# A change to a kernel

A Trainium2 kernel in Tile. Each change is traced through the code before it is run; then its result is given, and at the end why.

## The inputs

From the reference program:

~~~python
D_MODEL = 1024
BATCH = 1
SEQ = 256
DEPTH = 1
DEC_BATCH = 8
DEC_SEQ = 4
PAST_LEN = 1024
PAGE_SIZE = 128
CONV_DIM = 1024
CONV_WIDTH = 3
HEAD_DIM = 64
N_SLOTS = 8
GROUPS = ((128, 1), (512, 4), (2048, 16))
N_GROUPS = 3
ATTN_DIM = N_GROUPS * N_SLOTS * HEAD_DIM
ATTN_OUT = N_SLOTS * HEAD_DIM
Q_BLOCK = 128
PROJ_COLS = 3 * CONV_DIM + 3 * ATTN_DIM + 2 * D_MODEL
PEER_HEADS = 8
PEER_NKEYS = 128
PEER_EXPERTS = PEER_NKEYS * PEER_NKEYS
PEER_QDIM = 256
PEER_HALF = PEER_QDIM // 2
PEER_TOPK = 16
PEER_CHUNK = 256
EPS = 1e-6
kernel_name = 'hybrid_conv_dilated_attn_peer_step'
_drawn_inputs = setup_inputs
def setup_inputs(seed: int = 0) -> dict:
    key = jax.random.key(seed)
    ks = jax.random.split(key, 20)
    def nrm(k, shape, scale):
        return jax.random.normal(k, shape, jnp.float32) * scale
    def kvbuf(k, win):
        return nrm(k, (DEPTH, DEC_BATCH, min(win, PAST_LEN), 2, N_SLOTS, HEAD_DIM), 1.0)
    return {
        'x_prompt': nrm(ks[0], (BATCH, SEQ, D_MODEL), 1.0),
        'x_sample': nrm(ks[1], (DEC_BATCH, DEC_SEQ, D_MODEL), 1.0),
        'cache_kv_w128': kvbuf(ks[2], GROUPS[0][0]),
        'cache_kv_w512': kvbuf(ks[3], GROUPS[1][0]),
        'cache_kv_w2048': kvbuf(ks[4], GROUPS[2][0]),
        'state_conv': nrm(ks[5], (DEPTH, DEC_BATCH, CONV_WIDTH - 1, CONV_DIM), 1.0),
        'norm1_g': 1.0 + nrm(ks[6], (DEPTH, D_MODEL), 0.02),
        'w_in': nrm(ks[7], (DEPTH, D_MODEL, PROJ_COLS), D_MODEL ** -0.5),
        'conv_w': nrm(ks[8], (DEPTH, CONV_WIDTH, CONV_DIM), CONV_WIDTH ** -0.5),
        'w_out_a': nrm(ks[9], (DEPTH, CONV_DIM, D_MODEL), CONV_DIM ** -0.5),
        'w_out_b': nrm(ks[10], (DEPTH, ATTN_OUT, D_MODEL), ATTN_OUT ** -0.5),
        'w_o': nrm(ks[11], (DEPTH, D_MODEL, D_MODEL), D_MODEL ** -0.5),
        'norm2_g': 1.0 + nrm(ks[12], (DEPTH, D_MODEL), 0.02),
        'peer_wq': nrm(ks[13], (DEPTH, D_MODEL, PEER_HEADS * PEER_QDIM), D_MODEL ** -0.5),
        'peer_keys': nrm(ks[14], (DEPTH, 2, PEER_HEADS, PEER_NKEYS, PEER_HALF), PEER_HALF ** -0.5),
        'peer_u': nrm(ks[15], (DEPTH, PEER_EXPERTS, D_MODEL), D_MODEL ** -0.5),
        'peer_v': nrm(ks[16], (DEPTH, PEER_EXPERTS, D_MODEL), 0.3),
        'final_g': 1.0 + nrm(ks[17], (D_MODEL,), 0.02),
    }
def setup_inputs(seed=0):
    import zlib
    import numpy as np
    out = dict(_drawn_inputs(seed))
    spreads = {}
    factors = {'norm2_g': 2.813, 'final_g': 2.85}
    for name, (base, spread) in spreads.items():
        noise = np.random.default_rng([zlib.crc32(name.encode()), seed]).standard_normal(out[name].shape)
        drawn = base * np.exp(spread * noise) if base else spread * noise
        out[name] = __import__('jax').numpy.asarray(drawn.astype(out[name].dtype))
    for name, factor in factors.items():
        out[name] = (out[name] * factor).astype(out[name].dtype)
    return out
~~~

## The kernel

This version passes the check below. Parts that the changes do not touch are left out, as marked.

~~~python
from contextlib import ExitStack
import numpy as np
import concourse.bass as bass
import concourse.tile as tile
from concourse import bacc as _bacc
from concourse import mybir
from concourse.bass_utils import run_bass_kernel_spmd
F32 = mybir.dt.float32
F32R = mybir.dt.float32r
F16 = mybir.dt.float16
I32 = mybir.dt.int32
U32 = mybir.dt.uint32
AF = mybir.ActivationFunctionType
OP = mybir.AluOpType
AX = mybir.AxisListType
P = 128
D = 1024
NT = 288
NP = 256
NS = 32
KT = 8
SLOTS = 8
HD = 64
GROUPS = ((128, 1), (512, 4), (2048, 16))
PAST = 1024
EPS = 1e-6
HEADS = 8
TOPK = 16
NEXP = 16384
BIG = 1.0e30
CHUNK_G = (0, 1, 1, 1, 1, 2, 2)
SLOPES = [2.0 ** (-(s + 1)) for s in range(SLOTS)]
B_Q, B_K, B_V, B_CONV, B_AG, B_BG, B_WQ, B_U, B_VT = (
    0, 12, 24, 36, 60, 76, 96, 112, 240)
B_WO = 88
N_BLOCKS = 368
GT = 4
GSCALE = 16384.0
class Banks:
    def __init__(self, pool, tag, n, w=512):
        self.pool, self.tag, self.n, self.w, self.free, self.made, self.back = pool, tag, n, w, n, 0, 0
    def get(self):
        assert self.free > 0, self.tag
        self.free -= 1
        self.made += 1
        return self.pool.tile([P, self.w], F32, tag=self.tag, name=f"{self.tag}{self.made}", bufs=self.n)
    def put(self, n=1, later=False):
        if later:
            self.back += n
        else:
            self.free += n
    def tick(self):
        self.free += self.back
        self.back = 0
def emit(ctx, tc, a):
    nc = tc.nc
    V, S, T, G, SY = nc.vector, nc.scalar, nc.tensor, nc.gpsimd, nc.sync
    ctx.enter_context(tc.manual_schedule())
    cp = ctx.enter_context(tc.tile_pool(name="cp", bufs=1))
    wp = ctx.enter_context(tc.tile_pool(name="wp", bufs=1))
    ps = ctx.enter_context(tc.tile_pool(name="ps", bufs=1, space=bass.MemoryType.PSUM))
    acc = Banks(ps, "acc", 2)
    psb = ExitStack()
    bg = Banks(psb.enter_context(tc.tile_pool(name="psb", bufs=1, space=bass.MemoryType.PSUM)), "bg", 6)
    cst = cp.tile([P, 49], F32, name="cst")
    ident = cp.tile([P, P], F32, tag="id", name="ident")
    sum4, iota16, eps = cst[:, 0:32], cst[:, 32:48], cst[:, 48:49]
    p2 = ctx.enter_context(tc.tile_pool(name="p2", bufs=1))
    raws, halves = {}, {}
    loaded, split = [0], [0]
    RAW, SPLIT = 4, 3
    pool_lo = set(range(B_WQ + 5, B_U + 48, 2))
    def load_to(n):
        while loaded[0] < min(n, N_BLOCKS):
            i = loaded[0]
            raws[i] = wp.tile([P, D], F32, tag="raw", name=f"raw{i}", bufs=RAW)
            SY.dma_start(raws[i], a["wpack"][i])
            loaded[0] += 1
    def split_next():
        i = split[0]
        load_to(i + 1)
        hi = wp.tile([P, D], F32R, tag="whi", name=f"whi{i}", bufs=SPLIT)
        lo = wp.tile([P, D], F32R, tag="wlo", name=f"wlo{i}", bufs=SPLIT)
        raw = raws.pop(i)
        S.copy(hi, raw)
        (G if i in pool_lo else V).tensor_sub(lo, raw, hi.bitcast(F32))
        halves[i] = (hi, lo)
        split[0] += 1
        load_to(i + 1 + RAW)
    def split_ahead(b):
        while split[0] < N_BLOCKS and split[0] < b + SPLIT:
            split_next()
    def weights(b):
        split_ahead(b)
        return halves.pop(b)
    def mm3(out, w, x, first, last):
        (wh, wl), (xh, xl) = w, x
        T.matmul(out, wh, xh, start=first, stop=False)
        T.matmul(out, wh, xl, start=False, stop=False)
        T.matmul(out, wl, xh, start=False, stop=last)
    class Flow:
        def __init__(self):
            self.gens, self.pools = [], [bg]
        def add(self, g, every=1, after=0):
            self.gens.append([g, every, after, None])
        def step(self):
# ... lines 107 to 120 left out
        def drain(self):
            n = 0
            while self.gens:
                self.step()
                n += 1
                assert n < 10000, [(e[0].__name__, e[0].gi_frame.f_lineno, e[0].gi_frame.f_locals.get('s'), e[0].gi_frame.f_locals.get('st')) for e in self.gens] + [(x.tag, x.free) for x in self.pools]
            return n
    flow = Flow()
    def square_by(t, r, v):
        if t.shape[1] == 1:
            V.scalar_tensor_tensor(t, r, r, v, op0=OP.mult, op1=OP.mult)
        else:
            V.tensor_mul(t, r, r)
            V.tensor_mul(t, t, v)
    def rstd(pool, ss, name):
        w, n = ss.shape
        v, r, t = (pool.tile([P, n], F32, tag=f"rs_{c}", name=f"{name}_{c}", bufs=2)[:w] for c in "vrt")
        V.tensor_scalar(v, ss, 1.0 / D, EPS, op0=OP.mult, op1=OP.add)
        S.activation(t, ss, AF.Sqrt, bias=eps[:w], scale=1.0 / D)
        V.reciprocal(r, t)
        square_by(t, r, v)
        V.scalar_tensor_tensor(r, t, -3.0, r, op0=OP.add, op1=OP.mult)
        square_by(t, r, v)
        V.tensor_scalar(t, t, -12.0, 1.0 / 16.0, op0=OP.add, op1=OP.mult)
        V.tensor_mul(r, r, t)
        return r
    copies = []
    for g, (wb, step) in enumerate(((128, 124), (512, 254), (1024, 255))):
        for b in range(8):
            for r in range(0, wb - 4, step):
                copies.append((g, b, r, step))
    copies.sort(key=lambda c: (-c[0], c[1], c[2]))
    ncopied = [0]
    def copy_some(n):
        for _ in range(n):
            if ncopied[0] < len(copies):
                g, b, r, step = copies[ncopied[0]]
                SY.dma_start(a[f"kvs{g}"][b, r:r + step, :], a[f"cache{g}"][b, 4 + r:4 + r + step, :])
                ncopied[0] += 1
    x2d = a["x2_spill"]
    px = ctx.enter_context(tc.tile_pool(name="px", bufs=1))
    bias = px.tile([P, KT * NT], F32, tag="x", name="bias")
    ca = ExitStack()
    pa = ca.enter_context(tc.tile_pool(name="pa", bufs=1, side="right"))
    if True:
        with ExitStack() as c1:
            hH = p2.tile([P, KT, NT], F32R, tag="hi", name="hH")
            xf = p2.tile([P, KT, NT], F32, tag="lo", name="xf")
            uxH = pa.tile([P, KT, NT], F32R, tag="hi", name="uxH")
            uxL = pa.tile([P, KT, NT], F32R, tag="lo", name="uxL")
            ss = cp.tile([P, 3], F32, name="n1s")
            p1 = c1.enter_context(tc.tile_pool(name="p1", bufs=1))
            qT = p1.tile([P, 12, NT], F32, tag="qk", name="qT", bufs=2)
            kT = p1.tile([P, 12, NT], F32, tag="qk", name="kT", bufs=2)
            vn = p1.tile([P, 2, 1536], F32, tag="vn", name="vn")
            vs = p1.tile([96, 512], F32, name="vs")
            oT = p1.tile([P, 4, NT], F32, tag="oT", name="oT")
            biasP, biasS = bias[:, 0:1152], bias[:, 1152:2240]
            convw = p1.tile([P, 8, 3], F32, name="convw")
            stT = p1.tile([P, 8, 8, 2], F32, name="stT")
            cvo = p1.tile([P, 8, 18], F32, name="cvo")
            ones = p1.tile([P, P], F32, name="ones")
            g1T = p1.tile([P, KT], F32, name="g1T")
# ... lines 184 to 189 left out
            G.dma_start(cst, a["consts"][:, 128:177])
            G.dma_start(ident, a["consts"][:, 0:128])
            load_to(RAW)
            S.activation(ss[:1, 0:1], ones[:1, 0:1], AF.Sqrt)
            heat = bg.get()
            for _ in range(20):
                T.matmul(heat[:, :P], ones, ones, start=True, stop=True)
            bg.put()
            split_next()
            for k in range(KT):
                S.activation(uxH[:, k, :], xf[:, k, :], AF.Copy, scale=g1T[:, k:k + 1])
                V.scalar_tensor_tensor(uxL[:, k, :], xf[:, k, :], g1T[:, k:k + 1], uxH[:, k, :].bitcast(F32),
                                       op0=OP.mult, op1=OP.subtract)
            V.memset(bias[:, 1152:1153], 0.0)
            split_next()
            split_next()
            G.dma_start(biasS, a["biasS"])
            G.dma_start(biasP, a["biasP"])
            G.dma_start(convw, a["conv_wT"])
            G.dma_start(stT.rearrange("p a b c -> p a (b c)"), a["stateT"])
            wk = c1.enter_context(tc.tile_pool(name="wk", bufs=2))
            sc_t = Banks(wk, "sc", 3)
            pt_t = Banks(wk, "pt", 2)
            flow.pools += [sc_t, pt_t]
            clk = [0]
            xin = [(uxH, uxL)]
            def proj(b, banks=acc):
                w = weights(b)
                xH, xL = xin[0]
                clk[0] = b
                o = banks.get()
                for k in range(KT):
                    if k == KT // 2:
                        flow.step()
                    s = slice(k * P, (k + 1) * P)
                    if b:
                        mm3(o[:, :NT], (w[0][:, s], w[1][:, s]), (xH[:, k, :], xL[:, k, :]), k == 0, k == KT - 1)
                        continue
                    T.matmul(o[:, :NT], w[0][:, s], xH[:, k, :], start=k == 0, stop=False)
                    T.matmul(o[:, :NT], w[0][:, s], xL[:, k, :], start=False, stop=False)
                for k in range(0 if b else KT):
                    s = slice(k * P, (k + 1) * P)
                    T.matmul(o[:, :NT], w[1][:, s], xH[:, k, :], start=False, stop=k == KT - 1)
                return o[:, :NT]
            kvt = {}
            kv_n = [0]
            KV = 2
            def kv_load(n):
                while kv_n[0] < min(n, 28):
                    i = kv_n[0]
                    st, ch = divmod(i % 14, 7)
                    if i < 14 and i % 4 >= 2:
                        kvt[i] = pa.tile([P, KT * NT], F32, tag=("hi", "lo")[i % 2], name=f"kv{i}")[:, :2048]
                    else:
                        kvt[i] = wk.tile([P, 2048], F32, tag="kv", name=f"kv{i}", bufs=KV)
                    G.dma_start(kvt[i], a["kc" if i < 14 else "vc"][st, ch])
                    kv_n[0] += 1
            def softmax(t, n, name):
                m = wk.tile([P, 1], F32, tag="sm_m", name=f"{name}_m", bufs=4)
                l = wk.tile([P, 1], F32, tag="sm_l", name=f"{name}_l", bufs=4)
                V.reduce_max(m, t[:, :n], axis=AX.X)
                V.tensor_scalar_mul(m, m, -0.125)
                yield
                S.activation(t[:, :n], t[:, :n], AF.Exp, bias=m, scale=0.125, accum_out=l)
                yield
                V.reciprocal(l, l)
                V.tensor_scalar_mul(t[:, :n], t[:, :n], l)
                yield
            def attn_prompt(t, s):
                pr, hf = divmod(s, 2)
                rows = slice(64 * hf, 64 * hf + 64)
                nk = t + 1
                nb, w = 3 * nk, nk * P
                n = nb * P
                off = 0 if t == 0 else 384
                yield lambda: bg.free >= (nk if vdone[0] else nk + 1) and sc_t.free >= 1
                sc_t.free -= 1
                pb = [bg.get() for _ in range(nk)]
                for g in range(3):
                    dst = pb[0][:, g * w:(g + 1) * w] if t == 0 or g < 2 else pb[1][:, :w]
                    T.matmul(dst, qT[rows, g * 4 + pr, t * P:(t + 1) * P], kT[rows, g * 4 + pr, 0:w],
                             start=True, stop=True)
                yield
                sc = wk.tile([P, 1024], F32, tag="sc", name=f"sc{t}_{s}", bufs=sc_t.n)
                n1 = n if t == 0 else 512
                V.scalar_tensor_tensor(sc[:, :n1], biasP[:, off:off + n1], -8.0 * SLOPES[s], pb[0][:, :n1],
                                       op0=OP.mult, op1=OP.add)
                if t:
                    V.scalar_tensor_tensor(sc[:, 512:768], biasP[:, off + 512:off + 768], -8.0 * SLOPES[s],
                                           pb[1][:, :256], op0=OP.mult, op1=OP.add)
                bg.put(nk, later=True)
                yield from softmax(sc, n, f"pp{t}_{s}")
                yield lambda: bg.free >= nk and pt_t.free >= 1 and vdone[0]
                pt_t.free -= 1
                pt = wk.tile([P, 8, P], F32, tag="pt", name=f"pt{t}_{s}", bufs=pt_t.n)
                tbs = []
                for j0 in range(0, nb, 4):
                    j1 = min(nb, j0 + 4)
                    tb = bg.get()
                    tbs.append((tb, j0, j1))
                    for j in range(j0, j1):
                        T.transpose(tb[:, (j - j0) * P:(j - j0 + 1) * P], sc[:, j * P:(j + 1) * P], ident)
                sc_t.put(1, later=True)
                yield
                for tb, j0, j1 in tbs:
                    S.copy(pt[:, j0:j1, :].rearrange("p a b -> p (a b)"), tb[:, :(j1 - j0) * P])
                    bg.put(1, later=True)
                yield lambda: bg.free >= 1 and vdone[0]
                o = bg.get()
                for j in range(nb):
                    g, kb = divmod(j, nk)
                    T.matmul(o[rows, :P], vn[:, kb, g * 512 + s * HD:g * 512 + (s + 1) * HD], pt[:, j, :],
                             start=j == 0, stop=j == nb - 1)
                pt_t.put(1, later=True)
                yield
                V.tensor_copy(oT[rows, pr, t * P:(t + 1) * P], o[rows, :P])
                punits[0] += 1
                bg.put(1, later=True)
            sps = {}
            def sample_scores():
                for st in range(2):
                    qbd = []
                    for g in range(3):
                        qb = wk.tile([P, 4, 4, SLOTS, 4], F32, tag=f"qbd{g}", name=f"qbd{st}_{g}", bufs=1)
                        V.memset(qb, 0.0)
                        for pr in range(4):
                            for hf in range(2):
                                rows = slice(64 * hf, 64 * hf + 64)
                                c0 = NP + st * 16
                                V.tensor_copy(qb[rows, pr, :, 2 * pr + hf, :],
                                              qT[rows, g * 4 + pr, c0:c0 + 16].rearrange("p (b t) -> p b t", b=4))
                        qbd.append(qb)
                    yield lambda: bg.free >= 2
                    pb = [bg.get(), bg.get()]
                    for ch in range(7):
                        i = st * 7 + ch
                        kv_load(i + 1)
                        yield lambda: clk[0] >= 12 + 2 * i
                        kc = kvt.pop(i).rearrange("p (a b c) -> p a b c", a=4, b=4)
                        g = CHUNK_G[ch]
                        dst = pb[ch // 4][:, (ch % 4) * P:(ch % 4 + 1) * P]
                        for pr in range(4):
                            for b in range(4):
                                T.matmul(dst[32 * b:32 * b + 32, :], qbd[g][:, pr, b].rearrange("p s t -> p (s t)"),
                                         kc[:, pr, b, :], start=pr == 0, stop=pr == 3, tile_position=(0, 32 * b))
                        kv_load(min(i + 5, 14) if i < 12 else i + 3)
                        yield
                    while not kdone[0]:
                        yield
                    for g in range(3):
                        for pr in range(4):
                            for b in range(4):
                                T.matmul(pb[1][32 * b:32 * b + 32, 384 + 32 * g:416 + 32 * g],
                                         qbd[g][:, pr, b].rearrange("p s t -> p (s t)"), kT[:, g * 4 + pr, NP:NT],
                                         start=pr == 0, stop=pr == 3, tile_position=(0, 32 * b))
                    sps[st] = pb
                    yield
            def sample_rest(st):
                while st not in sps:
                    yield
                yield lambda: sc_t.free >= 1
                sc_t.free -= 1
                pb = sps[st]
                sc = wk.tile([P, 1024], F32, tag="sc", name=f"scS{st}", bufs=sc_t.n)
                V.tensor_add(sc[:, 0:512], pb[0], biasS[:, 0:512])
                V.tensor_add(sc[:, 512:896], pb[1][:, 0:384], biasS[:, 512:896])
                V.tensor_add(sc[:, 896:992], pb[1][:, 384:480], biasS[:, 896 + 96 * st:992 + 96 * st])
                bg.put(2, later=True)
                yield
                yield from softmax(sc, 992, f"ss{st}")
                while 1 not in sps or not vdone[0] or pv_next[0] < st and ch_next[0] < 4:
                    yield
                yield lambda: bg.free >= 3 and pt_t.free >= 1
                pt_t.free -= 1
                pt = wk.tile([P, 8, P], F32, tag="pt", name=f"ptS{st}", bufs=pt_t.n)
                ptn = wk.tile([96, P], F32, tag="ptn", name=f"ptn{st}", bufs=2)
                tbs = [bg.get() for _ in range(3)]
                for j in range(7):
                    T.transpose(tbs[j // 4][:, (j % 4) * P:(j % 4 + 1) * P], sc[:, j * P:(j + 1) * P], ident)
                T.transpose(tbs[2][:96, :P], sc[:, 896:992], ident)
                sc_t.put(1, later=True)
                yield
                S.copy(pt[:, 0:4, :].rearrange("p a b -> p (a b)"), tbs[0])
                S.copy(pt[:, 4:7, :].rearrange("p a b -> p (a b)"), tbs[1][:, :384])
                S.copy(ptn, tbs[2][:96, :P])
                bg.put(3, later=True)
                while pv_next[0] < st:
                    yield
                yield lambda: bg.free >= 1
                o = bg.get()
                for ch in range(7):
                    i = 14 + st * 7 + ch
                    kv_load(i + 1)
                    yield lambda: clk[0] >= 14 + 2 * i
                    vc = kvt.pop(i).rearrange("p (a b) -> p a b", a=4)
                    for b in range(4):
                        T.matmul(o[32 * b:32 * b + 32, :], pt[:, ch, 32 * b:32 * b + 32], vc[:, b, :],
                                 start=ch == 0, stop=False, tile_position=(0, 32 * b))
                    kv_load(i + 1 + KV)
                    ch_next[0] = ch
                    yield
                pv_next[0] += 1
                pt_t.put(1, later=True)
                for b in range(4):
                    T.matmul(o[32 * b:32 * b + 32, :], ptn[:, 32 * b:32 * b + 32], vs,
                             start=False, stop=True, tile_position=(0, 32 * b))
                yield lambda: sc_t.free >= 1
                sc_t.free -= 1
                on = wk.tile([P, 1024], F32, tag="sc", name=f"on{st}", bufs=sc_t.n)
                V.tensor_copy(on[:, :512], o)
                bg.put(1, later=True)
                yield lambda: bg.free >= 1
                tb = bg.get()
                for pr in range(4):
                    T.transpose(tb[:, pr * P:(pr + 1) * P], on[:, pr * P:(pr + 1) * P], ident)
                sc_t.put(1, later=True)
                yield
                for pr in range(4):
                    for hf in range(2):
                        rows = slice(64 * hf, 64 * hf + 64)
                        c0 = NP + st * 16
                        src = tb[rows, pr * P:(pr + 1) * P].rearrange("p (b s t) -> p b s t", b=4, s=8)
                        V.tensor_copy(oT[rows, pr, c0:c0 + 16].rearrange("p (b t) -> p b t", b=4),
                                      src[:, :, 2 * pr + hf, :])
                bg.put(1, later=True)
                sdone.add(st)
            kdone, vdone, sdone, pv_next, ch_next, punits = [False], [False], set(), [0], [0], [0]
            kv_load(2)
            diag = wk.tile([P, NT], F32, tag="t", name="diag", bufs=5)
            rrow = wk.tile([P, NT], F32, tag="t", name="rrow", bufs=5)
            ssum = wk.tile([P, NT], F32, tag="t", name="ssum", bufs=5)
            for k in range(KT):
                q = wk.tile([P, NT], F32, tag="t", name=f"sq{k}", bufs=5) if k else ssum
                S.activation(q, xf[:, k, :], AF.Square)
                if k:
                    V.tensor_add(ssum, ssum, q)
            hL = p2.tile([P, KT, NT], F32R, tag="lo", name="hL")
            def normalise():
                for k in range(0, KT, 2):
                    ks = slice(k, k + 2)
                    x = wk.tile([P, 1024], F32, tag="sc", name=f"xs{k}", bufs=sc_t.n)[:, :2 * NT]
                    x = x.rearrange("p (k c) -> p k c", k=2)
                    V.tensor_add(x, uxH[:, ks].bitcast(F32), uxL[:, ks].bitcast(F32))
                    yield
                    V.tensor_mul(x, x, rrow[:, None].broadcast_to([P, 2, NT]))
                    S.copy(hH[:, ks], x)
                    yield
                    V.tensor_sub(hL[:, ks], x, hH[:, ks].bitcast(F32))
                    yield
            early = []
            for i in range(12):
                o = proj(B_Q + i, bg if i < 3 else acc)
                if i < 3:
                    early.append(o)
                    if i < 2:
                        continue
                    b = bg.get()
                    for t in range(3):
                        w = P if t < 2 else NS
                        T.matmul(b[:w, t:t + 1], ssum[:, t * P:t * P + w], ones[:, 0:1], start=True, stop=True)
                    V.tensor_copy(ss[:, 0:2], b[:, 0:2])
                    V.tensor_copy(ss[:NS, 2:3], b[:NS, 2:3])
                    bg.put()
                    rs = rstd(cp, ss, "n1")
                    for t in range(3):
                        w = P if t < 2 else NS
                        V.tensor_scalar_mul(diag[:w, t * P:t * P + w], ident[:w, :w], rs[:w, t:t + 1])
                    continue
                if i == 3:
                    b = bg.get()
                    for t in range(3):
                        w = P if t < 2 else NS
                        T.matmul(b[:, t * P:t * P + w], ones[:w], diag[:w, t * P:t * P + w], start=True, stop=True)
                    S.copy(rrow, b[:, :NT])
                    bg.put()
                    flow.add(normalise())
                    for j, x in enumerate(early):
                        V.tensor_mul(qT[:, j, :], x, rrow)
                        bg.put()
                V.tensor_mul(qT[:, i, :], o, rrow)
                acc.put()
            flow.drain()
            xin[0] = (hH, hL)
            kv_load(4)
            flow.add(sample_scores())
            for i in range(12):
                flow.step()
                S.copy(kT[:, i, :], proj(B_K + i))
                acc.put()
            kdone[0] = True
            S.dma_start(a["kT_out"], kT)
            def v_nat(g, vt):
                prev = None
                for t in range(4):
                    if prev is not None:
                        pb, pt_, w = prev
                        dst = vn[:, pt_, g * 512:(g + 1) * 512] if pt_ < 2 else vs[32 * g:32 * g + 32, :]
                        S.copy(dst, pb[:w, :])
                        bg.put(1, later=True)
                        S.dma_start(a["v_out"][pt_ * P:pt_ * P + w, g * 512:(g + 1) * 512], dst)
                    if t < 3:
                        yield lambda: bg.free >= 1
                        b = bg.get()
                        w = P if t < 2 else NS
                        for i in range(4):
                            T.transpose(b[:w, i * P:(i + 1) * P], vt[i][:, t * P:t * P + w], ident)
                        prev = (b, t, w)
                        if t == 2:
                            vcount[0] += 1
                            yield
                if g == 2:
                    vdone[0] = True
            oH = p1.tile([P, 4, NT], F32R, name="oH")
            oL = p1.tile([P, 4, NT], F32R, name="oL")
            def split_o():
                yield lambda: punits[0] == 16
                S.copy(oH[:, :, :NP], oT[:, :, :NP])
                yield
                V.tensor_sub(oL[:, :, :NP], oT[:, :, :NP], oH[:, :, :NP].bitcast(F32))
                yield lambda: len(sdone) == 2
                S.copy(oH[:, :, NP:], oT[:, :, NP:])
                V.tensor_sub(oL[:, :, NP:], oT[:, :, NP:], oH[:, :, NP:].bitcast(F32))
            def prompt_all():
                units = [(0, s) for s in range(8)] + [(1, s) for s in range(8)]
                for u in units:
                    flow.add(attn_prompt(*u))
                    yield
                    yield
            flow.add(sample_rest(0))
            flow.add(sample_rest(1))
            flow.add(prompt_all())
            flow.add(split_o())
            vcount = [0]
            for g in range(3):
                vt = []
                for i in range(4):
                    flow.step()
                    while i >= 1 and vcount[0] < g:
                        flow.step()
                    v = wk.tile([P, NT], F32, tag="t", name=f"vt{g}_{i}", bufs=5)
                    S.copy(v, proj(B_V + g * 4 + i))
                    acc.put()
                    vt.append(v)
                flow.gens.insert(0, [v_nat(g, vt), 1, 0, None])
            while any(i in kvt for i in range(12)):
                flow.step()
            zH = pa.tile([P, KT, NT], F32R, tag="hi", name="zH")
            zL = pa.tile([P, KT, NT], F32R, tag="lo", name="zL")
            def conv(c):
                flow.step()
                cc = proj(B_CONV + 3 * c)
                cs = wk.tile([P, NT], F32, tag="t", name=f"cs{c}", bufs=5)
                S.copy(cs, cc)
                acc.put()
                flow.step()
                hh = proj(B_CONV + 3 * c + 1)
                ep = wk.tile([P, 2 + NP], F32, tag="ep", name=f"ep{c}", bufs=1)
                es = wk.tile([P, 8, 6], F32, tag="es", name=f"es{c}", bufs=1)
# ... lines 548 to 555 left out
                y = wk.tile([P, NT], F32, tag="t", name=f"cy{c}", bufs=5)
# ... lines 557 to 559 left out
                for i in (1, 2):
                    V.scalar_tensor_tensor(yp, ep[:, i:i + NP], convw[:, c, i:i + 1], yp, op0=OP.mult, op1=OP.add)
                    V.scalar_tensor_tensor(ysm, es[:, :, i:i + 4], convw[:, c, i:i + 1], ysm, op0=OP.mult, op1=OP.add)
                V.tensor_copy(cvo[:, c, 0:2], ep[:, NP:NP + 2])
                V.tensor_copy(cvo[:, c, 2:18].rearrange("p (b t) -> p b t", b=8), es[:, :, 4:6])
                V.tensor_mul(y, y, bb)
                acc.put()
                S.copy(zH[:, c, :], y)
                V.tensor_sub(zL[:, c, :], y, zH[:, c, :].bitcast(F32))
            for c in range(8):
# ... lines 570 to 572 left out
            mix = p1.tile([P, KT, NT], F32, tag="mix", name="mix")
            def gate_a(c, e):
                V.scalar_tensor_tensor(mix[:, c, :], e, 1.0, mix[:, c, :], op0=OP.add, op1=OP.mult)
                yield
            for c in range(8):
                flow.step()
                w = weights(B_AG + 2 * c)
                clk[0] = B_AG + 2 * c
                o = acc.get()
                for k in range(KT):
                    if k == KT // 2:
                        flow.step()
                    s = slice(k * P, (k + 1) * P)
                    mm3(o[:, :NT], (w[0][:, s], w[1][:, s]), (zH[:, k, :], zL[:, k, :]), k == 0, k == KT - 1)
                S.activation(mix[:, c, :], o[:, :NT], AF.Copy, scale=0.5)
# ... lines 588 to 590 left out
                e = wk.tile([P, NT], F32, tag="t", name=f"ga{c}", bufs=5)
                S.activation(e, gp, AF.Tanh, scale=0.5)
                acc.put()
                flow.add(gate_a(c, e))
            clk[0] = B_BG
            flow.drain()
            x2T = px.tile([P, KT, NT], F32, tag="x", name="x2T")
            G.dma_start(x2T, a["xT"])
            mixH = pa.tile([P, KT, NT], F32R, tag="hi", name="mixH")
            mixL = pa.tile([P, KT, NT], F32R, tag="lo", name="mixL")
            def gate_b(c, e, yb):
                V.scalar_tensor_tensor(e, e, 1.0, yb, op0=OP.add, op1=OP.mult)
                V.tensor_add(mix[:, c, :], mix[:, c, :], e)
                yield
                S.copy(mixH[:, c, :], mix[:, c, :])
                V.tensor_sub(mixL[:, c, :], mix[:, c, :], mixH[:, c, :].bitcast(F32))
            for c in range(0, 8, 2):
# ... lines 608 to 610 left out
                for f in range(2):
# ... lines 612 to 615 left out
                    yb = wk.tile([P, NT], F32, tag="t", name=f"yb{c}_{f}", bufs=5)
# ... lines 617 to 619 left out
                for f in range(2):
                    flow.step()
                    gp = proj(B_BG + 3 * (c // 2) + 1 + f)
                    e = wk.tile([P, NT], F32, tag="t", name=f"gb{c}_{f}", bufs=5)
# ... lines 624 to 631 left out
    ps2 = ctx.enter_context(tc.tile_pool(name="ps2", bufs=1, space=bass.MemoryType.PSUM))
    bg = Banks(ps2, "bh", 2)
    wide = Banks(ps2, "wide", 2, 1024)
    kp = ctx.enter_context(tc.tile_pool(name="kp", bufs=1))
    h2rep = kp.tile([P, D], F32, name="h2rep")
    ct2 = ExitStack()
    pt2 = ct2.enter_context(tc.tile_pool(name="pt2", bufs=1))
    g2T = pt2.tile([P, KT], F32, name="g2T")
    G.dma_start(g2T, a["g2T"])
    g2n = pt2.tile([P, D], F32, name="g2n")
    G.dma_start(g2n, a["g2n"])
    u2H = pt2.tile([P, KT, NT], F32R, name="u2H")
    u2L = pt2.tile([P, KT, NT], F32R, name="u2L")
    ssum = pt2.tile([P, NT], F32, name="ssum")
    ones = pt2.tile([P, P], F32, name="ones2")
    diag = pt2.tile([P, NP], F32, name="diag2")
    rrow = pt2.tile([P, NP], F32, name="rrow2")
    ss4 = pt2.tile([P, 4, NS], F32, name="ss4")
    xs4 = pt2.tile([P, KT, 4, NS], F32, name="xs4")
    x2 = [pt2.tile([P, D], F32, name=f"x2_{t}") for t in range(3)]
    uH = p2.tile([P, KT, NT], F32R, tag="hi", name="h2H")[:, :, :NP]
    uL = p2.tile([P, KT, NT], F32R, tag="lo", name="h2L")[:, :, :NP]
    V.memset(ones, 1.0)
    for c in range(8):
# ... lines 656 to 665 left out
        q = pt2.tile([P, NT], F32, tag="sq2", name=f"sq2_{c}", bufs=2) if c else ssum
# ... lines 667 to 671 left out
    def norm2():
# ... lines 673 to 678 left out
        ss = pt2.tile([P, 3], F32, name="n2s")
# ... lines 680 to 691 left out
        for k in range(0, KT, 2):
            h = pt2.tile([P, 2, NP], F32, tag="h2t", name=f"h2t{k}", bufs=2)
# ... lines 694 to 713 left out
    eidx = kp.tile([P, 32], I32, name="eidx")
    gateS = kp.tile([P, 32], F32, name="gateS")
    idxT = kp.tile([P, NP // GT, 2, GT], F16, name="idxT")
    gaT = kp.tile([P, NP // GT, 2, GT], F16, name="gaT")
    iotaR = kp.tile([P, P, 2], F16, name="iotaR")
# ... lines 719 to 722 left out
    tk = ct.enter_context(tc.tile_pool(name="tk", bufs=1, side="right"))
    keys = tk.tile([P, 16, P], F32, name="keys")
    G.dma_start(keys, a["keysT"])
    qh = tk.tile([P, 16, NT], F32, name="qh")
    scores = [tk.tile([P, 16, P], F32, tag="s", name=f"s_p{t}", bufs=2) for t in range(2)]
    scored = [0]
    def topk(s, nh, name, outs, ready):
        v = tk.tile([P, 8, 2, TOPK], F32, tag="v", name=f"{name}_v", bufs=2)
        ix = tk.tile([P, 8, 2, TOPK], U32, tag="ix", name=f"{name}_ix", bufs=2)
        ixf = tk.tile([P, 8, 2, TOPK], F32, tag="ixf", name=f"{name}_ixf", bufs=1)
        def top16(rows, cost):
            for src, vv, ii in rows:
                V.max(vv[:, 0:8], src)
# ... lines 736 to 753 left out
        cand = tk.tile([P, 8, TOPK, TOPK], F32, tag="cand", name=f"{name}_c", bufs=1)
# ... lines 755 to 760 left out
        sv = tk.tile([P, 8, TOPK], F32, tag="sv", name=f"{name}_sv", bufs=1)
        pos = tk.tile([P, 8, TOPK], U32, tag="pos", name=f"{name}_pos", bufs=1)
# ... lines 763 to 765 left out
        pa_ = tk.tile([P, 2, 8, TOPK], U32, tag="pab", name=f"{name}_pab", bufs=1)
        pf = tk.tile([P, 2, 8, TOPK], F32, tag="pf", name=f"{name}_pf", bufs=1)
# ... lines 768 to 771 left out
        ex = tk.tile([P, 8, TOPK], F32, tag="ex", name=f"{name}_ex", bufs=1)
# ... lines 773 to 775 left out
        for f in range(2):
            for h0 in range(0, nh, 4):
                hn = min(nh, h0 + 4) - h0
                hs = slice(h0, h0 + hn)
                eq = tk.tile([P, 4, TOPK, TOPK], F32, tag="eq", name=f"{name}_eq{f}_{h0}", bufs=1)
# ... lines 781 to 788 left out
        l = tk.tile([P, 8], F32, tag="l", name=f"{name}_l", bufs=1)
# ... lines 790 to 794 left out
    def topk_all():
        for t in range(2):
            r = [tk.tile([P, 8, TOPK], F32, tag=f"r{i}", name=f"r{t}_{i}", bufs=1) for i in range(3)]
# ... lines 798 to 804 left out
            gs = tk.tile([P, P], F32, tag="gs", name=f"gs{t}", bufs=1)
# ... lines 806 to 811 left out
        s = tk.tile([P, 16, P], F32, tag="s", name="s_smp", bufs=2)
# ... lines 813 to 820 left out
        i1s = tk.tile([P, 2, TOPK], F32, name="i1s")
        i2s = tk.tile([P, 2, TOPK], F32, name="i2s")
        yield from topk(s, 2, "ts", (i1s, i2s, gateS.rearrange("p (h k) -> p h k", h=2)), lambda h: True)
        V.scalar_tensor_tensor(i1s, i1s, 128.0, i2s, op0=OP.mult, op1=OP.add)
# ... lines 825 to 828 left out
    def topk_some(x):
        budget[0] = min(budget[0], 1.0) + x
        while budget[0] > 0 and not done[0]:
            r = next(gen, 0)
            if r == 0:
                done[0] = True
            elif r is None:
                return
            else:
                budget[0] -= r
    def key_scores(j0):
        for t in range(2):
            b = bg.get()
            for j in range(4):
                T.matmul(b[:, j * P:(j + 1) * P], qh[:, j0 + j, t * P:(t + 1) * P], keys[:, j0 + j, :],
                         start=True, stop=True)
            S.activation(scores[t][:, j0:j0 + 4, :].rearrange("p a b -> p (a b)"), b, AF.Copy, scale=r2[0][:, t:t + 1])
            bg.put()
        scored[0] = j0 + 4
# ... lines 848 to 868 left out
        g, dst = gated[0], act[i // 64][:, i % 64, :]
# ... lines 870 to 877 left out
    def place_new(u, full):
        tt = slice(u * 8, u * 8 + 8)
        f = full.rearrange("p (t i) -> p i t", t=8)
        for c in range(2):
            n = min(max(held[0] - 64 * c, 0), 64)
            if n < 64:
                S.activation(act[c][:, n:, tt], f[:, 64 * c + n:64 * c + 64, :], AF.Copy, scale=1.0 / GSCALE)
    def place_held(u, full):
        tt = slice(u * 8, u * 8 + 8)
        f = full.rearrange("p (t i) -> p i t", t=8)
        for c in range(2):
            n = min(max(held[0] - 64 * c, 0), 64)
            if n:
                sl = act[c][:, :n, tt]
                V.scalar_tensor_tensor(sl, f[:, 64 * c:64 * c + n, :], 1.0 / GSCALE, sl, op0=OP.mult, op1=OP.mult)
        wide.put()
        gated[0] = u * 8 + 8
    def gates():
        def hot(u):
            z = u % 3
            e = hots[:, 0:z + 2:z + 1].rearrange("p f (q i t) -> p f q i t", q=2, t=2)
            w = (hots[:, 6:8].rearrange("p a b -> p (a b)") if z == 2 else wgts[:, z]).rearrange(
                "p (f q i t) -> p f q i t", f=2, q=2, t=2)
            sh = [P, 2, 2, P, 2]
            V.tensor_tensor(e, iotaR[:, None, None].broadcast_to(sh),
                            idxT[:, u].rearrange("p f (q o t) -> p f q o t", o=1, t=2).broadcast_to(sh), op=OP.is_equal)
            V.tensor_tensor(w, e[:, 0:1].broadcast_to(sh),
                            gaT[:, u].rearrange("p f (q o t) -> p f q o t", o=1, t=2).broadcast_to(sh), op=OP.mult)
            return e, w
# ... lines 907 to 926 left out
    def gate_some(i):
        n = 3 + NP // GT
        while stepped[0] < min(n, (i - first[0]) * n / (124 - first[0])):
            assert next(gg, 1) is None
            stepped[0] += 1
# ... lines 932 to 935 left out
    pact0 = ctx.enter_context(tc.tile_pool(name="pact0", bufs=1))
    act[0] = pact0.tile([P, 64, NP], F32, name="act0")
    for i in range(128):
        if not done[0]:
            topk_some(1.6 if i % 2 else 2.4)
        elif gg is None:
            ct.close()
            pact1 = ra.enter_context(tc.tile_pool(name="pact1", bufs=1, side="right"))
            act[1] = pact1.tile([P, 64, NP], F32, name="act1")
            oh = coh.enter_context(tc.tile_pool(name="oh", bufs=1))
            wgts = oh.tile([P, 2, 1024], F16, name="wgts")
            hots = px.tile([P, 8, 512], F16, tag="x", name="hots")
# ... lines 948 to 970 left out
    p3 = ctx.enter_context(tc.tile_pool(name="p3", bufs=1))
    vacc = [wide.get() for _ in range(2)]
    wsp = {}
    aa = px.tile([P, 2, 2, 2 * NP], F32R, tag="x", name="aa")
    def split_w(i):
        if i >= P or i in wsp:
            return
        src = act[i // 64][:, i % 64:i % 64 + 2, :].rearrange("p a b -> p (a b)")
        ah, al = aa[:, i // 2 % 2, 0, :], aa[:, i // 2 % 2, 1, :]
        S.copy(ah, src)
        V.tensor_sub(al, src, ah.bitcast(F32))
        for j in range(2):
            wsp[i + j] = (ah[:, j * NP:(j + 1) * NP], al[:, j * NP:(j + 1) * NP])
    def run_v(i):
        wh, wl = weights(B_VT + i)
        ah, al = wsp.pop(i)
        for t in range(2):
            tt = slice(t * P, (t + 1) * P)
            for j, (x, w) in enumerate(((ah, wh), (ah, wl), (al, wh))):
                for n in range(2):
                    nn = slice(n * 512, (n + 1) * 512)
                    T.matmul(vacc[t][:, nn], x[:, tt], w[:, nn], start=i == 0 and j == 0, stop=i == 127 and j == 2)
    accS = p3.tile([P, D], F32, name="accS")
    G.memset(accS, 0.0)
    G.dma_start(accS[:NS, :], x2d[NP:NT, :])
    def sparse():
        prev = None
        for j in range(34):
            if j < 32:
                gt = p2.tile([P, 2 * D], F32, tag=("hi", "lo")[j % 2], name=f"gt{j}")
                G.indirect_dma_start(out=gt, out_offset=None, in_=a["uv"],
                                     in_offset=bass.IndirectOffsetOnAxis(ap=eidx[:, j:j + 1], axis=0))
            if prev is not None:
                pg, pj = prev
                dot = p3.tile([P, 1], F32, tag="dot", name=f"dot{pj}", bufs=2)
# ... lines 1006 to 1016 left out
    def finish(x, t):
        w = x.shape[0]
        ss = p3.tile([P, 1], F32, tag="fss0", name=f"fss{t}", bufs=2)[:w]
        S.activation(fin[:w, D:], x, AF.Square, accum_out=ss)
        r = rstd(p3, ss, f"fin{t}")
        V.scalar_tensor_tensor(x, x, r, fin[:w, :D], op0=OP.mult, op1=OP.mult)
        SY.dma_start(a["y"][t * P:t * P + w, :], x)
    sp = sparse()
    steps = lambda i: max(i - 2, 0) * 4 // 7
    V_END = 126
    split_w(0)
    for i in range(V_END):
# ... lines 1029 to 1033 left out
        if i == 120:
            assert next(sp, 1) == 1
            fin = p2.tile([P, 2 * D], F32, tag="hi", name="fin")
            x2f = p2.tile([P, 2, D], F32, tag="lo", name="x2f")
# ... lines 1038 to 1051 left out
    def run_tail(t, nn):
        tt = slice(t * P, (t + 1) * P)
        o = vacc[t][:, nn]
        for i in range(2):
            (ah, al), (wh, wl) = wsp[126 + i], ws[i]
            for j, (x, w) in enumerate(((ah, wh), (ah, wl), (al, wh))):
                T.matmul(o, x[:, tt], w[:, nn], start=False, stop=i == 1 and j == 2)
    def add_rows(t, nn):
        V.tensor_add(x2f[:, t, nn], x2f[:, t, nn], vacc[t][:, nn])
        ss = p3.tile([P, 1], F32, tag=f"fss{nn.start}", name=f"fss{t}_{nn.start}", bufs=2)
        S.activation(fin[:, D + nn.start:D + nn.stop], x2f[:, t, nn], AF.Square, accum_out=ss)
        return ss
# ... lines 1064 to 1067 left out
    sums = [[], []]
# ... lines 1069 to 1071 left out
    def row_scale(t):
        V.tensor_add(sums[t][0], sums[t][0], sums[t][1])
        return rstd(p3, sums[t][0], f"fin{t}")
    def write_rows(t, nn, r):
        V.scalar_tensor_tensor(x2f[:, t, nn], x2f[:, t, nn], r, fin[:, nn], op0=OP.mult, op1=OP.mult)
        SY.dma_start(a["y"][t * P:(t + 1) * P, nn], x2f[:, t, nn])
# ... lines 1078 to 1088 left out
    def cols(w, k, tiles):
        return np.ascontiguousarray(w.reshape(k, P, tiles, P).transpose(2, 1, 0, 3)).reshape(tiles, P, k * P)
# ... lines 1091 to 1094 left out
    bg = np.concatenate([wb[:, None], win[68:76].reshape(4, 2, P, D)], 1).reshape(12, P, D)
    bg = np.concatenate([bg, cols(f["w_o"][0], KT, 8)], 0)
# ... lines 1097 to 1135 left out
    def dist_mask(dq, win, dil):
        ok = (dq >= 0) & (dq <= win) & (dq % dil == 0)
        return np.where(ok, dq.astype(np.float32), np.float32(BIG))
# ... lines 1139 to 1149 left out
    for st in range(2):
# ... lines 1151 to 1156 left out
OUTS = {"y": (NT, D), "kT_out": (P, 12, NT), "v_out": (NT, 1536), "conv_out": (P, 8, 18),
        "kvs0": (8, 124, D), "kvs1": (8, 508, D), "kvs2": (8, 1020, D)}
def build(d, extra=None):
    nc = _bacc.Bacc("TRN2", target_bir_lowering=False, num_devices=1)
    a = {k: nc.dram_tensor(k, v.shape, mybir.dt.from_np(v.dtype), kind="ExternalInput").ap() for k, v in d.items()}
    for k, s in {**OUTS, **(extra or {})}.items():
        a[k] = nc.dram_tensor(k, s, F32, kind="ExternalOutput").ap()
    a["x2_spill"] = nc.dram_tensor("x2_spill", (NT, D), F32, kind="Internal").ap()
    with tile.TileContext(nc) as tc, ExitStack() as ctx:
        emit(ctx, tc, a)
    return nc
# ... lines 1168 to 1172 left out
    kT = np.asarray(r["kT_out"])
# ... lines 1174 to 1188 left out
~~~

## The check

Each version is built for the chip and then run in the instruction-level simulator with its race detector on. The run must end, and the outputs must be finite and agree with the reference within bounds. A version can fail by a data race, a semaphore race, a deadlock, NaN or inf, wrong values, a read of memory that it has not written, or a refusal by the build. The simulator fills memory that was never written with NaN and refuses most reads of bytes that still belong to an earlier tile. Tile gives a tile its slot at its first write; tiles of one tag take their slots in the order in which the code first writes them, while other ready work may be reordered; a deadlock over slots is found when the kernel is built.

## Change 1, to the kernel above

~~~diff
--- before.py
+++ after.py
@@ -208,7 +208,7 @@
             G.dma_start(convw, a["conv_wT"])
             G.dma_start(stT.rearrange("p a b c -> p a (b c)"), a["stateT"])
             wk = c1.enter_context(tc.tile_pool(name="wk", bufs=2))
-            sc_t = Banks(wk, "sc", 3)
+            sc_t = Banks(wk, "sc", 4)
             pt_t = Banks(wk, "pt", 2)
             flow.pools += [sc_t, pt_t]
             clk = [0]
@@ -255,55 +255,65 @@
                 V.reciprocal(l, l)
                 V.tensor_scalar_mul(t[:, :n], t[:, :n], l)
                 yield
-            def attn_prompt(t, s):
-                pr, hf = divmod(s, 2)
-                rows = slice(64 * hf, 64 * hf + 64)
+            def attn_prompt(t, pr):
+                heads = (2 * pr, 2 * pr + 1)
+                rows = (slice(0, 64), slice(64, 128))
                 nk = t + 1
                 nb, w = 3 * nk, nk * P
                 n = nb * P
                 off = 0 if t == 0 else 384
-                yield lambda: bg.free >= (nk if vdone[0] else nk + 1) and sc_t.free >= 1
-                sc_t.free -= 1
-                pb = [bg.get() for _ in range(nk)]
-                for g in range(3):
-                    dst = pb[0][:, g * w:(g + 1) * w] if t == 0 or g < 2 else pb[1][:, :w]
-                    T.matmul(dst, qT[rows, g * 4 + pr, t * P:(t + 1) * P], kT[rows, g * 4 + pr, 0:w],
-                             start=True, stop=True)
-                yield
-                sc = wk.tile([P, 1024], F32, tag="sc", name=f"sc{t}_{s}", bufs=sc_t.n)
-                n1 = n if t == 0 else 512
-                V.scalar_tensor_tensor(sc[:, :n1], biasP[:, off:off + n1], -8.0 * SLOPES[s], pb[0][:, :n1],
-                                       op0=OP.mult, op1=OP.add)
-                if t:
-                    V.scalar_tensor_tensor(sc[:, 512:768], biasP[:, off + 512:off + 768], -8.0 * SLOPES[s],
-                                           pb[1][:, :256], op0=OP.mult, op1=OP.add)
-                bg.put(nk, later=True)
-                yield from softmax(sc, n, f"pp{t}_{s}")
-                yield lambda: bg.free >= nk and pt_t.free >= 1 and vdone[0]
-                pt_t.free -= 1
-                pt = wk.tile([P, 8, P], F32, tag="pt", name=f"pt{t}_{s}", bufs=pt_t.n)
-                tbs = []
-                for j0 in range(0, nb, 4):
-                    j1 = min(nb, j0 + 4)
-                    tb = bg.get()
-                    tbs.append((tb, j0, j1))
-                    for j in range(j0, j1):
-                        T.transpose(tb[:, (j - j0) * P:(j - j0 + 1) * P], sc[:, j * P:(j + 1) * P], ident)
-                sc_t.put(1, later=True)
-                yield
-                for tb, j0, j1 in tbs:
-                    S.copy(pt[:, j0:j1, :].rearrange("p a b -> p (a b)"), tb[:, :(j1 - j0) * P])
-                    bg.put(1, later=True)
-                yield lambda: bg.free >= 1 and vdone[0]
-                o = bg.get()
-                for j in range(nb):
-                    g, kb = divmod(j, nk)
-                    T.matmul(o[rows, :P], vn[:, kb, g * 512 + s * HD:g * 512 + (s + 1) * HD], pt[:, j, :],
-                             start=j == 0, stop=j == nb - 1)
-                pt_t.put(1, later=True)
-                yield
-                V.tensor_copy(oT[rows, pr, t * P:(t + 1) * P], o[rows, :P])
-                punits[0] += 1
+                yield lambda: bg.free >= (2 if vdone[0] else 3) and sc_t.free >= 2
+                sc_t.free -= 2
+                scs = [wk.tile([P, 992], F32, tag="sc", name=f"sc{t}_{heads[h]}", bufs=sc_t.n) for h in range(2)]
+                for gs in (range(3),) if t == 0 else (range(2), range(2, 3)):
+                    if gs.start:
+                        yield lambda: bg.free >= (2 if vdone[0] else 3)
+                    pb = [bg.get() for _ in range(2)]
+                    for g in gs:
+                        for h in range(2):
+                            T.matmul(pb[h][:, (g - gs.start) * w:(g - gs.start + 1) * w],
+                                     qT[rows[h], g * 4 + pr, t * P:(t + 1) * P], kT[rows[h], g * 4 + pr, 0:w],
+                                     start=True, stop=True)
+                    yield
+                    c0, c1 = gs.start * w, gs.stop * w
+                    for h in range(2):
+                        V.scalar_tensor_tensor(scs[h][:, c0:c1], biasP[:, off + c0:off + c1], -8.0 * SLOPES[heads[h]],
+                                               pb[h][:, :c1 - c0], op0=OP.mult, op1=OP.add)
+                    bg.put(2, later=True)
+                sm = [softmax(scs[h], n, f"pp{t}_{heads[h]}") for h in range(2)]
+                while True:
+                    if [next(x, 1) for x in sm] == [1, 1]:
+                        break
+                    yield
+                o = None
+                for j0 in range(0, nb, 3):
+                    yield lambda: bg.free >= (3 if o is None else 2) and pt_t.free >= 1 and vdone[0]
+                    pt_t.free -= 1
+                    pt = wk.tile([P, 8, P], F32, tag="pt", name=f"pt{t}_{pr}_{j0}", bufs=pt_t.n)
+                    tbs = []
+                    for h in range(2):
+                        tb = bg.get()
+                        tbs.append(tb)
+                        for j in range(3):
+                            T.transpose(tb[:, j * P:(j + 1) * P], scs[h][:, (j0 + j) * P:(j0 + j + 1) * P], ident)
+                    if o is None:
+                        o = bg.get()
+                    if j0 + 3 == nb:
+                        sc_t.put(2, later=True)
+                    yield
+                    for h in range(2):
+                        S.copy(pt[:, 4 * h:4 * h + 3, :].rearrange("p a b -> p (a b)"), tbs[h][:, :3 * P])
+                    bg.put(2, later=True)
+                    yield
+                    for j in range(j0, j0 + 3):
+                        g, kb = divmod(j, nk)
+                        for h in range(2):
+                            T.matmul(o[rows[h], :P], vn[:, kb, g * 512 + heads[h] * HD:g * 512 + (heads[h] + 1) * HD],
+                                     pt[:, 4 * h + j - j0, :], start=j == 0, stop=j == nb - 1)
+                    pt_t.put(1, later=True)
+                yield
+                V.tensor_copy(oT[:, pr, t * P:(t + 1) * P], o[:, :P])
+                punits[0] += 2
                 bg.put(1, later=True)
             sps = {}
             def sample_scores():
@@ -350,7 +360,7 @@
                 yield lambda: sc_t.free >= 1
                 sc_t.free -= 1
                 pb = sps[st]
-                sc = wk.tile([P, 1024], F32, tag="sc", name=f"scS{st}", bufs=sc_t.n)
+                sc = wk.tile([P, 992], F32, tag="sc", name=f"scS{st}", bufs=sc_t.n)
                 V.tensor_add(sc[:, 0:512], pb[0], biasS[:, 0:512])
                 V.tensor_add(sc[:, 512:896], pb[1][:, 0:384], biasS[:, 512:896])
                 V.tensor_add(sc[:, 896:992], pb[1][:, 384:480], biasS[:, 896 + 96 * st:992 + 96 * st])
@@ -395,7 +405,7 @@
                              start=False, stop=True, tile_position=(0, 32 * b))
                 yield lambda: sc_t.free >= 1
                 sc_t.free -= 1
-                on = wk.tile([P, 1024], F32, tag="sc", name=f"on{st}", bufs=sc_t.n)
+                on = wk.tile([P, 992], F32, tag="sc", name=f"on{st}", bufs=sc_t.n)
                 V.tensor_copy(on[:, :512], o)
                 bg.put(1, later=True)
                 yield lambda: bg.free >= 1
@@ -427,7 +437,7 @@
             def normalise():
                 for k in range(0, KT, 2):
                     ks = slice(k, k + 2)
-                    x = wk.tile([P, 1024], F32, tag="sc", name=f"xs{k}", bufs=sc_t.n)[:, :2 * NT]
+                    x = wk.tile([P, 992], F32, tag="sc", name=f"xs{k}", bufs=sc_t.n)[:, :2 * NT]
                     x = x.rearrange("p (k c) -> p k c", k=2)
                     V.tensor_add(x, uxH[:, ks].bitcast(F32), uxL[:, ks].bitcast(F32))
                     yield
@@ -510,9 +520,11 @@
                 S.copy(oH[:, :, NP:], oT[:, :, NP:])
                 V.tensor_sub(oL[:, :, NP:], oT[:, :, NP:], oH[:, :, NP:].bitcast(F32))
             def prompt_all():
-                units = [(0, s) for s in range(8)] + [(1, s) for s in range(8)]
+                units = [(0, s) for s in range(4)] + [(1, s) for s in range(4)]
                 for u in units:
                     flow.add(attn_prompt(*u))
+                    yield
+                    yield
                     yield
                     yield
             flow.add(sample_rest(0))
~~~

### Trace

1. The hunks, in order.
- `sc_t`: 3 to 4 slots of tag "sc" in `wk`.
- `attn_prompt(t, pr)`: now two heads per unit. It takes two "sc" tiles `scs` of [128, 992], two "bg" banks per score round, one "pt" tile per round of 3 blocks, and one bank `o` for both heads. It writes `oT[:, pr, ...]` on 128 partitions and does `punits += 2`.
- `scS{st}`, `on{st}`, `xs{k}`: width 1024 to 992.
- `prompt_all`: 8 units (t, pr), 4 yields between launches.

2. SBUF: does `wk` still fit? "sc" was 3 × 4096 = 12288 bytes per partition and is now 4 × 3968 = 15872, a growth of 3584. No other tile grows. The total cannot be closed, because lines 184 to 189 and parts of conv are left out. This stays an open risk.

3. The 992 width. `scS` is written in 0:512, 512:896 and 896:992, and `softmax(sc, 992, ...)` reads exactly that. `on` uses `[:, :512]`. `xs` uses 2·288 = 576. `scs` uses n = 384 (t=0) or 768 (t=1). Every index is in bounds.

4. Score matmuls. For t=0, w=128 and `gs = range(3)`: columns 0:128, 128:256 and 256:384 of `pb[h]`. For t=1, w=256: `range(2)` gives 0:256 and 256:512, then `range(2,3)` gives 0:256 of two fresh banks.
- Each matmul has `start=True, stop=True`, so nothing accumulates and clearing bits leaves earlier data readable.
- Head 0 reads partitions 0:64 and head 1 reads 64:128, so these are different row tiles issued alternately. The Trainium skill, "PSUM — Partial Sum Buffer", states that two row tiles may not write one bank at the same time. Here `pb[h]` gives each head its own bank within a unit.

5. Bias add. For t=0, c0,c1 = 0,384 and it reads `biasP[:, 0:384]`. For t=1, it reads 384:896 with `pb[h][:, :512]`, then 896:1152 with `pb[h][:, :256]` into `scs[h][:, 512:768]`. That ends at the 1152 of `biasP` and matches the old offsets. The slope is `SLOPES[heads[h]]`. One input is PSUM and one is SBUF, on VectorE, which is legal. All n columns are written before `softmax`.

6. Softmax lockstep. Each generator yields three times, and the fourth `next` returns 1 for both, so the loop ends. Are four slots of "sm_m" and "sm_l" enough? A softmax runs only while its owner holds an "sc" count, so at most 4 are live: two pairs, or one pair plus the two samples. A fifth starts only after an owner's transposes are traced, which follow the last read of `m` and `l`. Four slots suffice.

7. Transposes and `pt`. For t=0 there is one round, j0=0. For t=1, j0=0 and 3. `tb[:, 0:384]` receives `scs[h]` blocks j0..j0+2. `S.copy` fills `pt[:, 0:3]` for h=0 and `pt[:, 4:7]` for h=1. The matmul reads `pt[:, 4*h + j - j0]`, which is 0..2 or 4..6, so unwritten slots 3 and 7 are never read. `sc_t.put(2)` fires at `j0 + 3 == nb`, after the last transposes.

8. PV accumulation: do two groups in bank `o` clear each other's written-bits? Head 0 writes `o[0:64, :128]` (quadrants 0 and 1) and head 1 writes `o[64:128, :128]` (quadrants 2 and 3), each with `start=j == 0`. The same PSUM page states that a start clears bits only on the quadrants it writes, and that different column tiles may share a bank on disjoint partitions. Both use K=128 rows, so they are the same row tile. For t=1, j=0..5 maps to (g,kb) = (0,0),(0,1),(1,0)…(2,1), and score block j sits at g·256 + kb·128, which agrees. `V.tensor_copy` reads all 128 partitions, all of them written. The wait includes `vdone[0]`, so `vn` is complete.

9. Slot order of "bg". `o = bg.get()` is called in the transpose step, but its first write comes two yields later. Tile gives the slot at first write, so the count is merely reserved early, which is conservative. Every get follows a guard: 2 (or 3) for scores, 3 then 2 for PV. Every put follows the traced last reader. At most 6 banks are live in program order, and the same holds for "sc" (4) and "pt" (2).

10. Can the Python flow stall?
- Before `vdone`, the score guard needs 3 free and takes 2, leaving one for `v_nat`. The sample scores hold 2 banks until `sample_rest` takes an "sc" count. `sample_rest(0)` and `(1)` are added before `prompt_all`, so they can take theirs first. `v_nat` needs only one bank, so `vdone` arrives.
- After `vdone`, long-held banks are one sample `o` and prompt `o` tiles. A prompt unit holding `o` and waiting for round j0=3 still holds 2 "sc", so at most two such units exist, which with the sample holds 3 banks and leaves 3, at least the 2 needed.
- A unit waiting for its second score round holds no bank.

11. Cycle over "pt" and "sc"? Sample 0 holds a "pt" through its chunk loop. Sample 1 may take the second once `ch_next[0] >= 4`, releasing its "sc" in that same step. Prompts then stall on `pt_t.free` while holding up to 4 "sc".
- Sample 0 executes `pt_t.put(1)` before `yield lambda: sc_t.free >= 1`, so a prompt gets that "pt", runs its rounds and frees two "sc".
- Banks at that point are two sample `o` plus up to two prompt `o`, leaving 2, enough for a j0=3 round. If one "sc"-holding unit has no `o` yet, at most one prompt `o` is mid-PV, leaving 3. Units in their final step release without waiting.
- Sample chunks wait on `clk[0] >= 14 + 2*i`, at most 68, and `clk[0] = B_BG` = 76 before the drain.

12. Completion. 8 units × 2 = 16 meets `punits[0] == 16`, so `split_o` reads `oT[:, :, :NP]` after all eight copies. `flow.drain()` precedes `x2T`, which reuses the "x" slot of `bias`. `while any(i in kvt ...)` depends only on `sample_scores`, which has finished before. The body of `step` is left out, so its tick and guard timing is not traced. The removed block took no waits with it that are not restated: the bank, "sc", "pt" and `vdone` guards all return.

13. Forecast. No certain fault was found. The riskiest new access is the interleaved accumulation of two heads into bank `o`, closed by `o[rows[h], :P]`, which puts them on disjoint quadrants. Next is the pair of row-tile matmuls, closed by `pb[h]`. The remaining possible failures, in the order they would be met, are a stall of the flow during tracing and a refusal for the 3584 extra SBUF bytes. A pass is expected.

Verdict before the run: it passes the check (chance of passing: 72 in 100).

### Result

The version passed the check. It also gave the right result on a Trainium2 chip.

## Why change 1 passed

A near version failed with a data race:

~~~text
PsumBankConflict: PSUM bank conflict (core 0): PE WRITE(bg45_2611) and the earlier PE WRITE(bg45_2611) both use PSUM bank 5, partitions 0-31, and nothing orders them: the earlier instruction is PE instruction #1643 and engine PE is only synchronized with PE instructions through #1620. PSUM collision: two Tensor Engine matmuls from different row tiles (stationary operands at SBUF partitions 0 and 64, tiling mode 64x128) write the same PSUM bank quadrant (partitions 0-127 and 0-127) without ordering. The PE array runs different row tiles of one tiling mode concurrently; on trn2 this is NRT error 1004 (PSUM_COLLISION) at 4 or more fp32 columns per matmul and silently wrong sums at 1-2 columns.
[cut]
~~~

From that version to this one:

~~~diff
--- before.py
+++ after.py
@@ -263,28 +263,22 @@
                 n = nb * P
                 off = 0 if t == 0 else 384
-                yield lambda: bg.free >= (nk + 1 if vdone[0] else nk + 2) and sc_t.free >= 2
+                yield lambda: bg.free >= (2 if vdone[0] else 3) and sc_t.free >= 2
                 sc_t.free -= 2
-                pb = [bg.get() for _ in range(nk + 1)]
-                if t == 0:
-                    spots = [(h, g, pb[h][:, g * w:(g + 1) * w]) for g in range(3) for h in range(2)]
-                else:
-                    spots = [(0, 2, pb[1][:, 0:w]), (1, 0, pb[2][:, 0:w]), (0, 0, pb[0][:, 0:w]),
-                             (1, 1, pb[2][:, w:2 * w]), (0, 1, pb[0][:, w:2 * w]), (1, 2, pb[1][:, w:2 * w])]
-                for h, g, dst in spots:
-                    T.matmul(dst, qT[rows[h], g * 4 + pr, t * P:(t + 1) * P], kT[rows[h], g * 4 + pr, 0:w],
-                             start=True, stop=True)
-                yield
-                scs = []
-                for h in range(2):
-                    sc = wk.tile([P, 992], F32, tag="sc", name=f"sc{t}_{heads[h]}", bufs=sc_t.n)
-                    n1 = n if t == 0 else 512
-                    V.scalar_tensor_tensor(sc[:, :n1], biasP[:, off:off + n1], -8.0 * SLOPES[heads[h]],
-                                           pb[h * nk][:, :n1], op0=OP.mult, op1=OP.add)
-                    if t:
-                        V.scalar_tensor_tensor(sc[:, 512:768], biasP[:, off + 512:off + 768],
-                                               -8.0 * SLOPES[heads[h]], pb[1][:, h * w:(h + 1) * w],
-                                               op0=OP.mult, op1=OP.add)
-                    scs.append(sc)
-                bg.put(nk + 1, later=True)
+                scs = [wk.tile([P, 992], F32, tag="sc", name=f"sc{t}_{heads[h]}", bufs=sc_t.n) for h in range(2)]
+                for gs in (range(3),) if t == 0 else (range(2), range(2, 3)):
+                    if gs.start:
+                        yield lambda: bg.free >= (2 if vdone[0] else 3)
+                    pb = [bg.get() for _ in range(2)]
+                    for g in gs:
+                        for h in range(2):
+                            T.matmul(pb[h][:, (g - gs.start) * w:(g - gs.start + 1) * w],
+                                     qT[rows[h], g * 4 + pr, t * P:(t + 1) * P], kT[rows[h], g * 4 + pr, 0:w],
+                                     start=True, stop=True)
+                    yield
+                    c0, c1 = gs.start * w, gs.stop * w
+                    for h in range(2):
+                        V.scalar_tensor_tensor(scs[h][:, c0:c1], biasP[:, off + c0:off + c1], -8.0 * SLOPES[heads[h]],
+                                               pb[h][:, :c1 - c0], op0=OP.mult, op1=OP.add)
+                    bg.put(2, later=True)
                 sm = [softmax(scs[h], n, f"pp{t}_{heads[h]}") for h in range(2)]
                 while True:
~~~

The fragile place is the pair of score matmuls. Head 0 takes its stationary operand `qT[rows[h], ...]` from partitions 0:64 and head 1 from 64:128, so the two are different row tiles, issued alternately. The rule comes from the Trainium skill, "PSUM — Partial Sum Buffer": different row tiles may not write one bank at the same time, even in disjoint columns. The message agrees.

The near version broke it for t=1. Its `spots` put `(0, 2, pb[1][:, 0:w])` and `(1, 2, pb[1][:, w:2 * w])` into one tile. That matches a message naming `bg45_2611` for both writes, with operands at partitions 0 and 64, and every other tile in `spots`, on both branches, takes one head, so these two are the pair. Placing them first and last in the list left only TensorE queue order between them, which the message does not count as ordering.

This version writes `pb[h][:, ...]` only, one bank per head, and moves g=2 to a second round, `range(2, 3)`, with two fresh banks from `bg.get()`. The kernel before the change ran one head per unit, so its `pb` tiles saw one row tile.

The shared `o` is legal: both heads contract over all 128 partitions and `o[rows[h], :P]` separates them by column tile and quadrant. The chip run gave the right result.

The trace in hindsight. Step 4 decided it: it named the row-tile rule and closed it with `pb[h]`, which the near version lacked for t=1. Step 13 ranked that access second, behind `o`; the near run shows it was the live hazard.

Step 10 is false where it counts one sample `o` after `vdone`. `pv_next[0] += 1` runs before sample 0 puts its bank back, so sample 1 can hold an `o` too. Two prompt `o` then leave 2 banks and not 3, as step 11 counts, and 2 is still enough.

Step 12 is false where it says that `sample_scores` has finished before the `while any(i in kvt ...)` loop. `clk[0]` is at most 35 there, and chunks 12 and 13 wait for 36 and 38. The loop still ends, because it asks only for chunks 0 to 11, and chunk 11 waits for 34.

The pass settles both open doubts: the 3584 extra bytes per partition (15872 against 12288) fit, and the flow does not stall. Step 2 rested on left-out lines. Steps 9 to 12 rested on the unprinted `step`. Step 11's `clk[0] = B_BG` bound of 68 against 76 recounts correctly.

To carry over. When a change interleaves matmuls whose stationary operands start at different SBUF partitions, such as two 64-row heads, check on every branch of the loop that each PSUM tile is written by one row tile only. Disjoint columns or distance in issue order do not separate them.
